# A change to a kernel

A Trainium2 kernel in Tile. Each change is traced through the code before it is run; then its result is given, and at the end why.

## The inputs

From the reference program:

~~~python
D_MODEL = 1024
BATCH = 1
SEQ = 2048
DEPTH = 1
CONV_WIDTH = D_MODEL
CONV_K = 3
N_Q_HEADS = 16
N_KV_HEADS = 4
HEAD_DIM = 64
ATTN_WIDTH = N_Q_HEADS * HEAD_DIM
KV_WIDTH = N_KV_HEADS * HEAD_DIM
WINDOW = 128
BLOCK = 128
N_BRANCHES = 2
EPS = 1e-6
NEG_INF = -1e30
IN_SIZES = (CONV_WIDTH, CONV_WIDTH, CONV_WIDTH, CONV_WIDTH,
            ATTN_WIDTH, KV_WIDTH, KV_WIDTH, ATTN_WIDTH,
            N_BRANCHES * D_MODEL)
IN_COLS = sum(IN_SIZES)
SPLIT_POINTS = tuple(int(c) for c in np.cumsum(IN_SIZES)[:-1])
kernel_name = "hybrid_shortconv_swa_sink_gated_block"
_drawn_inputs = setup_inputs
def setup_inputs(seed: int = 0) -> dict:
    key = jax.random.key(seed)
    ks = jax.random.split(key, 12)
    f32 = jnp.float32
    x = jax.random.normal(ks[0], (BATCH, SEQ, D_MODEL), f32)
    norm_g = 1.0 + 0.05 * jax.random.normal(ks[1], (DEPTH, D_MODEL), f32)
    w_in = jax.random.normal(ks[2], (DEPTH, D_MODEL, IN_COLS), f32) * D_MODEL ** -0.5
    conv_w = jax.random.normal(ks[3], (DEPTH, CONV_K, CONV_WIDTH), f32) * CONV_K ** -0.5
    q_norm_g = 1.0 + 0.05 * jax.random.normal(ks[4], (DEPTH, HEAD_DIM), f32)
    k_norm_g = 1.0 + 0.05 * jax.random.normal(ks[5], (DEPTH, HEAD_DIM), f32)
    sinks = 0.5 * jax.random.normal(ks[6], (DEPTH, N_Q_HEADS), f32)
    w_conv_out = jax.random.normal(ks[7], (DEPTH, CONV_WIDTH, D_MODEL), f32) * CONV_WIDTH ** -0.5
    w_attn_out = jax.random.normal(ks[8], (DEPTH, ATTN_WIDTH, D_MODEL), f32) * ATTN_WIDTH ** -0.5
    gate_b = 0.02 * jax.random.normal(ks[9], (DEPTH, N_BRANCHES * D_MODEL), f32)
    w_out = jax.random.normal(ks[10], (DEPTH, D_MODEL, D_MODEL), f32) * D_MODEL ** -0.5
    return {"x": x, "norm_g": norm_g, "w_in": w_in, "conv_w": conv_w,
            "q_norm_g": q_norm_g, "k_norm_g": k_norm_g, "sinks": sinks,
            "w_conv_out": w_conv_out, "w_attn_out": w_attn_out,
            "gate_b": gate_b, "w_out": w_out}
def setup_inputs(seed=0):
    import zlib
    import numpy as np
    out = dict(_drawn_inputs(seed))
    spreads = {}
    factors = {'q_norm_g': 8.0, 'k_norm_g': 8.0, 'sinks': 200.0, 'gate_b': 8.0}
    for name, (base, spread) in spreads.items():
        noise = np.random.default_rng([zlib.crc32(name.encode()), seed]).standard_normal(out[name].shape)
        drawn = base * np.exp(spread * noise) if base else spread * noise
        out[name] = __import__('jax').numpy.asarray(drawn.astype(out[name].dtype))
    for name, factor in factors.items():
        out[name] = (out[name] * factor).astype(out[name].dtype)
    return out
~~~

## The kernel

This version passes the check below. Parts that the changes do not touch are left out, as marked.

~~~python
from contextlib import ExitStack
import concourse.bass as bass
import concourse.tile as tile
from concourse import mybir
from concourse.masks import make_identity
from concourse._compat import with_exitstack
F32 = mybir.dt.float32
F32R = mybir.dt.float32r
I32 = mybir.dt.int32
AF = mybir.ActivationFunctionType
ALU = mybir.AluOpType
AX = mybir.AxisListType
P = 128
D = 1024
KC = D // P
T = 1024
H = 512
HB = H // P
NB = T // P
NH = 16
NKV = 4
G = NH // NKV
HD = 64
UC = 256
KP = KC // 2
EPS = 1e-6
NEG = -1e30
RSQRT_MAGIC = 0x5F3759DF
WARM = 10
Q_TWO = 0
WOVEN = 4
KV_BIG, W_FROM = 2, 8
W_LOADS = 0
KV_ORDER = 0
N_TAP, N_B = 3 * KC, 2 * KC
C_B, C_Q, C_K = N_TAP, N_TAP + N_B, N_TAP + N_B + 1
C_G = C_K + 1
C_S = C_G + KC
NC = C_S + NKV * 4
NC_WIDE = 96
COL_V, COL_B, COL_C, COL_Z = 0, 1024, 2048, 3072
COL_Q, COL_K, COL_VV, COL_ZA = 4096, 5120, 5376, 5632
COL_GA, COL_GB = 6656, 7680
COLS = {"q": COL_Q, "k": COL_K, "v": COL_VV, "b": COL_B, "ga": COL_GA, "gb": COL_GB, "z": COL_Z, "za": COL_ZA}
LH, UH = slice(0, HD), slice(HD, P)
QUADS = [slice(32 * k, 32 * k + 32) for k in range(4)]
TURN_WAIT = 3
V_, F_, B_, X_, L_, O_, S_ = 4, 2, 4, 9, 10, 13, 15
HALVES = (LH, UH)
FORMS = (1, 8, 5, 6, 2, 7, 3, 4)
Q_PARTS = [1, 4, 4, 0]
Q_SUMS = [8, 7, 6, 3]
ROOT = (1, 1, 1, 0)
BY_PE = [1, 1, 1, 0]
OP_X = [1, 1, 1, 7, 7, 7, 8, 11]
OP_P = [3, 2, 3, 4, 4, 4, 5, 6]
OP_L = [7, 8, 7, 7, 8, 7, 9, 7]
OP_R = [11, 13, 13, 14, 12, 14, 11, 14]
OP_F = [
    10, 15, 8, 12, 12, 18, 17, 19, 16, 16, 21, 22, 24, 22, 24, 24, 11, 15, 8, 11, 25, 23, 23, 25, 14,
    15, 19, 17, 29, 29, 29, 29]
OP_S = [15, 16, 16, 19, 21, 17, 23, 23, 20, 19, 22, 22, 27, 21, 23, 28]
OP_K = [11, 12, 18, 22, 8, 13, 20, 32, 15, 31, 26, 28, 39, 36]
# ... lines 64 to 67 left out
    "ga0+ga1 k q0 v q1 q2 cv0 q3 cv1 cv2 b0 cv3 ga3 b1 cv4 cv5 cv6 b2 cv7 gb1 b3 gb3 ga2 gb0 "
    "gb2 z0 z1 z2 z3 za0 za1 za2+za3 ya0+ya1 ya2+ya3 yb0+yb1 yb2+yb3")
STATS_AT = 115
ORDER = (1, 5, 6, 2, 7, 3, 4)
PAIR_PIECES = ((0, 0), (0, 1), (1, 0), (1, 1), (0, 2), (1, 2), (0, 3), (1, 3))
SUM_AT = {5: 0, 6: 1, 7: 2, 4: 3}
RAW_AT = {1: (0, 0), 2: (1, 0), 3: (1, 1)}
SET_AHEAD = 3
Z_AHEAD = 2
Y_AHEAD = 4
SET_STEP = 3
H_AT = (3, 15, 28, 80)
W_AT = [18, 30, 67, 84]
ADD_WAIT = 2
K_LOAD = 4
K_WAIT = 10
H_UP = 3
SUM_WAIT = 6
AT0 = [
    51, 56, 62, 66, 72, 78, 82, 87, 93, 99, 103, 108, 113, 119, 123, 127, 130, 135, 139, 142, 146, 149,
    153, 156, 160, 164, 167, 170, 174, 177, 181, 184]
AT1 = [
    41, 48, 56, 61, 67, 72, 75, 81, 84, 87, 90, 96, 99, 105, 109, 115, 119, 123, 126, 129, 132, 138,
    141, 144, 147, 150, 154, 157, 161, 164, 168, 174]
EVAC = {(0, 0): 3, (1, 1): 4, (0, 1): 5, (1, 0): 6}
@with_exitstack
def block_kernel(
    ctx: ExitStack,
    tc: tile.TileContext,
    x: bass.AP,
    xt: bass.AP,
    consts_in: bass.AP,
    wkv: bass.AP,
    w_in: bass.AP,
    w_conv_out: bass.AP,
    w_attn_out: bass.AP,
    w_out: bass.AP,
    out: bass.AP,
):
    nc = tc.nc
    S = x.shape[1]
    NT = S // T
    x2, out2, xt2, w_in2 = x[0], out[0], xt, w_in
    w_co, w_ao, w_o = w_conv_out, w_attn_out, w_out[0]
    consts = ctx.enter_context(tc.tile_pool(name="consts", bufs=1))
    oppool = ctx.enter_context(tc.tile_pool(name="oppool", bufs=28))
    wpool = ctx.enter_context(tc.tile_pool(name="wpool", bufs=8))
    rawpool = ctx.enter_context(tc.tile_pool(name="rawpool", bufs=4))
    big = ctx.enter_context(tc.tile_pool(name="big", bufs=19))
    upool = ctx.enter_context(tc.tile_pool(name="upool", bufs=2))
    small = ctx.enter_context(tc.tile_pool(name="small", bufs=12))
    ps_x = ctx.enter_context(tc.tile_pool(name="ps_x", bufs=2, space=bass.MemoryType.PSUM))
    ps_y = ctx.enter_context(tc.tile_pool(name="ps_y", bufs=1, space=bass.MemoryType.PSUM))
    ps_s = ctx.enter_context(tc.tile_pool(name="ps_s", bufs=1, space=bass.MemoryType.PSUM))
    ps_m = ctx.enter_context(tc.tile_pool(name="ps_m", bufs=3, space=bass.MemoryType.PSUM))
    dram = ctx.enter_context(tc.tile_pool(name="dram", bufs=1, space=bass.MemoryType.DRAM))
    def slot(shape, dt, name):
        return big.tile(shape, dt, tag="big", name=name)
    def optile(name, shape=(P, 2, H), dt=F32R):
        return oppool.tile(list(shape), dt, tag="op", name=name)
    def x_bank(name):
        return ps_x.tile([P, H], F32, tag="x", name=name)
    def mbank(name):
        return ps_m.tile([P, HB, P], F32, tag="m", name=name)
    ET = mybir.EngineType
    ctx.enter_context(tc.manual_schedule(
        engines={ET.PE, ET.Activation, ET.DVE, ET.Pool, ET.SP}))
    q2d = [[dram.tile([P, 2 * NB, 2, 2, HD], F32, name=f"q2d{t}_{j}") for j in range(NKV)]
           for t in range(NT)]
    kd = [dram.tile([NKV, P, 2, T], F32, name=f"kd{t}") for t in range(NT)]
    vd = dram.tile([NKV, HD, S // HD + 2, P], F32, name="vd")
    rkd = [None] + [dram.tile([NKV, 2 * NB, HD], F32, name=f"rkd{t}") for t in range(1, NT)]
    od = [dram.tile([KC, P, T], F32, name=f"od{t}") for t in range(NT)]
    ocd = [dram.tile([KC, P, T], F32, name=f"ocd{t}") for t in range(NT)]
    ycd = [dram.tile([KC, P, T], F32, name=f"ycd{t}") for t in range(NT)]
    hd = [None] + [dram.tile([KC, P, T], F32, name=f"hd{t}") for t in range(1, NT)]
    sd = {}
    for key in [(k, t) for t in range(NT) for k in "hca"][1:] + [("w", 0)]:
        sd[key] = dram.tile([4, KP, P, H], F32, name="sd" + "_".join(str(i) for i in key))
    yd = [dram.tile([KC, P, T], F32, name=f"yd{t}") for t in range(NT)]
    md = [dram.tile([KC, P, T], F32, name=f"md{t}") for t in range(NT)]
    gd = [[dram.tile([KC, P, T], F32, name=f"gd{t}_{i}") for i in range(2)] for t in range(NT)]
    def hs(q):
        return slice(q * H, (q + 1) * H)
    cols = consts.tile([P, NC_WIDE], F32, name="cols")[:, 0:NC]
# ... lines 153 to 156 left out
    seen = small.tile([P, 1], F32, tag="sx", bufs=3, name="seen")
    nc.scalar.activation(out=seen, in_=zf[:, 0:1], func=AF.Sqrt)
    ident = consts.tile([P, P], F32, name="ident")
    make_identity(nc, ident)
    ones = slot([P, P], F32, "ones")
    nc.gpsimd.memset(ones, 1.0)
    mask_f = slot([P, 2, HD], F32, "mask_f")
    for h in range(2):
        nc.gpsimd.affine_select(
            out=mask_f[:, h, :], in_=ones[:, 0:HD], pattern=[[1, HD]], compare_op=ALU.is_gt,
            fill=0.0, base=h * HD, channel_multiplier=-1)
    mask_i = consts.tile([P, HD], I32, name="mask_i")
    for h in range(2):
        nc.gpsimd.tensor_copy(mask_i[HALVES[h]], mask_f[HALVES[h], h, :])
    negc = consts.tile([P, HD], F32, name="negc")
    nc.gpsimd.memset(negc, NEG)
    sink_r = cols[:, C_S:NC].rearrange("p (j h c) -> p j h c", h=2, c=2)
    nsink_r = consts.tile([P, NKV, 2, 2], F32, name="nsink_r")
    gqk = consts.tile([P, 1], F32, name="gqk")
    hbias = consts.tile([P, 2 * KC], F32, name="hbias")
    def zero_prev():
        for j in range(NKV):
            nc.gpsimd.dma_start(vd[j, :, 0:2].rearrange("k n d -> k (n d)"), zf[LH, 0 : 2 * P])
    def prep_cols():
        nc.vector.tensor_scalar(
            out=gqk, in0=cols[:, C_Q : C_Q + 1], scalar1=cols[:, C_K : C_K + 1],
            scalar2=HD ** -0.5, op0=ALU.mult, op1=ALU.mult)
        nc.vector.tensor_scalar(
            out=hbias, in0=cols[:, C_B:C_Q], scalar1=0.5, scalar2=None, op0=ALU.mult)
        nc.vector.tensor_scalar(
            out=nsink_r, in0=sink_r, scalar1=-1.0, scalar2=None, op0=ALU.mult)
    def tap(i, c):
        return cols[:, i * KC + c : i * KC + c + 1]
    halo = consts.tile([P, KC, 2], F32, name="halo")
    class Woven:
        def __init__(self):
            self.steps, self.inside = [], False
        def one(self):
            if self.steps and not self.inside:
                self.inside = True
                self.steps.pop(0)()
                self.inside = False
        def chain(self, *steps):
            left = list(steps)
            def step():
                left.pop(0)()
            self.steps.extend([step] * len(steps))
            def upto():
                while left:
                    self.one()
            return upto
        def some(self, n):
            for _ in range(n):
                self.one()
        def __getattr__(self, name):
            f = getattr(nc.vector, name)
            def g(*args, **kw):
                r = f(*args, **kw)
                self.one()
                return r
            return g
    vec = Woven()
    def rsqrt(a, n, name, src, scale, then, root=False):
        r = small.tile([P, n], F32, tag="sm", name=f"{name}_r")
        t = small.tile([P, n], F32, tag="sm", name=f"{name}_t")
        ts, stt = nc.vector.tensor_scalar, nc.vector.scalar_tensor_tensor
        first = lambda: ts(out=a, in0=src, scalar1=scale, scalar2=EPS, op0=ALU.mult, op1=ALU.add)
        if root:
            def rooted():
                first()
                nc.scalar.activation(out=t, in_=a, func=AF.Sqrt)
# ... lines 228 to 240 left out
        return vec.chain(*steps, lambda: then(r))
    def split(hi, lo, src):
        nc.scalar.copy(hi, src)
        return vec.tensor_tensor(out=lo, in0=src, in1=hi.bitcast(F32), op=ALU.subtract)
    def add(o, a, b, eng=None):
        return (eng or vec).tensor_tensor(out=o, in0=a, in1=b, op=ALU.add)
    def sub(o, a, b, eng=None):
        return (eng or vec).tensor_tensor(out=o, in0=a, in1=b, op=ALU.subtract)
    def mul(o, a, b, eng=None):
        return (eng or vec).tensor_tensor(out=o, in0=a, in1=b, op=ALU.mult)
    plan, raws, ready, used, todo = [], {}, [], [0], []
    WRING, RAWS = 8, 4
    paired = set()
    live, rawlive = [0], [0]
    def load_half(i=None):
# ... lines 256 to 260 left out
        if kind == "R":
            raw = rawpool.tile([P, 2, H], F32, tag="raw", name=name)
# ... lines 263 to 266 left out
        else:
            raw = rawpool.tile([P, 2, KP, P], F32, tag="raw", name=name)
# ... lines 269 to 277 left out
    def ahead_loads():
        n = todo[0][0] if todo else len(ready)
        while len(raws) < min(2 * len(plan), 2 * n + 4) and rawlive[0] < RAWS:
            load_half()
    def wpair(name):
        return [wpool.tile([P, KP * UC], F32R, tag="w", name=f"{name}{i}") for i in "hl"]
    def pieces_of(n):
        kind, srcs, key = plan[n]
        name = "w" + "_".join(str(i) for i in key)
        w = {}
        def two(hi, lo, src):
            return (lambda: nc.scalar.copy(hi, src),
                    lambda: vec.tensor_tensor(
                        out=lo, in0=src, in1=hi.bitcast(F32), op=ALU.subtract))
        if kind == "R":
            return w, []
        if kind:
            def pair(h, m1, m2, nm):
                hi, lo = (v.rearrange("p (i j c) -> p i j c", i=2, c=P) for v in wpair(f"{name}_{nm}"))
                for i, m in enumerate((m1, m2)):
                    w[m] = (hi[:, i], lo[:, i])
                return two(hi, lo, raws[2 * n + h])
            if kind == "P":
                return w, [(2, 1, lambda h=h: pair(h, (h, 0), (h, 1), f"p{h}")) for h in range(2)]
            def single():
                if n in paired:
                    hl = [slot([P, KP, P], F32R, f"{name}_d{i}") for i in "hl"]
                else:
                    d = wpool.tile([P, 2, KP, P], F32R, tag="w", name=f"{name}_d")
                    hl = [d[:, 0], d[:, 1]]
                w[4] = tuple(hl)
                return two(*hl, raws[2 * n + 1][:, 1])
            def sums():
                ra, rb = raws[2 * n], raws[2 * n + 1]
                def f():
                    sub(ra[:, 0], ra[:, 0], rb[:, 0])
                    summed.append(vec.chain(
                        lambda: add(rb[:, 0], rb[:, 0], rb[:, 1]),
                        lambda: sub(rb[:, 1], rb[:, 1], ra[:, 0]),
                        lambda: sub(ra[:, 1], ra[:, 1], rb[:, 1])))
                return (lambda: None, f)
            summed = []
            def of_sums(*args):
                summed[0]()
                return pair(*args)
            def single_sums():
                hi, lo = single()
                _, f = sums()
                def g():
                    lo()
                    f()
                return hi, g
# ... lines 330 to 346 left out
    def piece():
        if not todo and (len(ready) > used[0] or not open_prep()):
            return None
        n, i, cost, last, f = todo[0]
        need = [2 * n + i] if plan[n][0] == "P" else [2 * n, 2 * n + 1][: 1 + min(i, 1)]
        if live[0] + cost > WRING or any(k not in raws for k in need):
            return None
        todo.pop(0)
        live[0] += cost
        rawlive[0] -= last
        return f()
    def force(n, m):
        while m not in ready[n]:
            ab = piece()
            assert ab is not None, (plan[n], m, live)
            for f in ab:
                f()
    def unit(key):
        n = used[0]
        assert plan[n][2] == key, (plan[n][2], key)
        while len(ready) <= n:
            open_prep()
        used[0] += 1
        return n
    Y0 = ps_y.tile([P, H], F32, tag="y", name="Y")
    USES = (({1, 2}, 2), ({5, 6}, 2), ({7, 3}, 2), ({4}, 1))
    done = {}
    B_AT = {(0, 0): 1, (1, 0): 2, (0, 1): 8, (1, 1): 3}
    def product(ps, u, n, ops, start):
        force(u, n)
        hi, lo = ready[u][n]
# ... lines 378 to 387 left out
    def spare(name):
        return consts.tile([P, H], F32, tag="s5", bufs=2, name=name)
    def flat_bank(name):
        return mbank(name).rearrange("p b q -> p (b q)")
    def sunit(key, ops, fin, two=False, other=False):
        u = unit(key)
        nm = "_".join(str(i) for i in key)
# ... lines 395 to 397 left out
        Y = flat_bank(f"Y{nm}") if other else Y0
# ... lines 399 to 427 left out
        nm = "_".join(str(i) for i in key)
# ... lines 429 to 464 left out
    def into(dst, val, vector=False):
        if isinstance(val, tuple):
            add(dst, *val)
        elif vector:
            vec.tensor_copy(dst, val)
        else:
            nc.scalar.copy(dst, val)
    def plain(val, name):
        if isinstance(val, tuple):
            t = slot([P, H], F32, name)
            add(t, *val)
            return t
        return val
    def x_load(t, b, eng):
        xt = optile(f"x{t}_{b}", (P, D), F32)
        r0 = t * T + b * P
        eng.dma_start(xt, x2[r0 : r0 + P, :])
        return xt
    def x_square(xt, ss, i, junk=None):
        nc.scalar.activation(out=xt if junk is None else junk, in_=xt, func=AF.Square, accum_out=ss[:, i : i + 1])
    def x_rsqrt(t, b0, n, ss, dst, root=False):
        ms = small.tile([P, n], F32, tag="sm", name=f"ms{t}_{b0}")
        return rsqrt(ms, n, f"hr{t}_{b0}", ss, 1.0 / D, lambda r: nc.vector.tensor_copy(dst, r), root)
    def x_roots(t, q, rs, pt=None):
        if pt is None:
            pt = mbank(f"ptr{t}_{q}")
        for b in range(HB):
            nc.tensor.transpose(pt[:, b, :], rs[:, b : b + 1].to_broadcast([P, P]), ident)
        rb = slot([P, H], F32, f"rb{t}_{q}")
        nc.scalar.copy(rb, pt.rearrange("p b q -> p (b q)"))
        return rb
    def gain(c):
        return cols[:, C_G + c : C_G + c + 1]
    def x_norm(h, c, rb):
        vec.scalar_tensor_tensor(
            out=h, in0=h, scalar=gain(c), in1=rb, op0=ALU.mult, op1=ALU.mult)
    def new_op(nm, m, j, ops):
        o = optile(f"op{nm}_{m}_{j}")
        ops.setdefault(m, {})[j] = o
        return o
    def op_split(t, m, j, src, ops):
        o = new_op(f"h{t}", m, j, ops)
        split(o[:, 0], o[:, 1], src)
    def raw_load(t, q, c, st):
        h = st["raw"][c, q] = slot([P, H], F32, f"h{t}_{q}_{c}")
        nc.gpsimd.dma_start(h, xt2[c * P : (c + 1) * P, t * T + q * H : t * T + (q + 1) * H])
    def norm_l(t, c, st):
        x_norm(st["raw"][c, 0], c, st["rb"][0])
    def third(c, st):
        raw = st["raw"]
        sub(raw[c - 1, 1], raw[c, 1], raw[c - 1, 1])
    def norm_r(t, c, st):
        x_norm(st["raw"][c, 1], c, st["rb"][1])
    def first_sum(j, st):
        raw = st["raw"]
        sub(raw[2 * j, 0], raw[2 * j, 1], raw[2 * j, 0])
    def second_sum(j, st):
        raw = st["raw"]
        sub(raw[2 * j, 0], raw[2 * j + 1, 1], raw[2 * j, 0])
    def last_sum(j, st, to=None):
        raw = st["raw"]
        o = st.setdefault("t4", {})[j] = raw[2 * j, 0] if to is None else to
        sub(o, raw[2 * j + 1, 0], raw[2 * j, 0])
    def form(t, m, j, st):
        raw = st["raw"]
        src = {8: (0, 1), 1: (0, 0), 2: (1, 0), 3: (1, 1), 5: (0, 0), 6: (0, 0), 7: (0, 1)}.get(m)
        op_split(t, m, j, raw[2 * j + src[0], src[1]] if src else st["t4"][j], st["ops"])
    tick = [0]
    at = {}
    def put(n, f):
        at.setdefault(max(n, tick[0] + 1), []).append(f)
    def later(f):
        put(tick[0] + 1, f)
    def run(gen):
        while True:
            tick[0] += 1
            if next(gen, gen) is gen:
                tick[0] -= 1
                return
            hi, lo = (piece() if tick[0] >= W_FROM else None) or (None, None)
            if hi:
                hi()
            fs = at.pop(tick[0], [])
            for f in fs[:3]:
                f()
            if lo:
                lo()
            for f in fs[3:]:
                f()
            ahead_loads()
            vec.some(WOVEN)
    def turn4(src, name):
        pt = mbank(name)
        for b in range(HB):
            nc.tensor.transpose(pt[:, b, :], src[:, b * P : (b + 1) * P], ident)
        return pt
    rtok = consts.tile([P, NB], F32, name="rtok")
    class KV:
        def __init__(self):
            self.banks, self.ss, self.nats = {}, {}, {}
        def squares(self, n):
            q, i = divmod(n, 2)
            if i == 0:
                self.ss[q] = small.tile([P, 4 * HB], F32, tag="ss", bufs=3, name=f"kss0_{q}")
# ... lines 569 to 579 left out
        def values(self, n):
            rooted[n // 2]()
            for b in (2 * n, 2 * n + 1):
# ... lines 583 to 586 left out
                vec.scalar_tensor_tensor(
                    out=v[:, :, 1], in0=src, scalar=r, in1=v[:, :, 0].bitcast(F32),
                    op0=ALU.mult, op1=ALU.subtract)
                for e, half in enumerate(HALVES):
                    nc.gpsimd.dma_start(
                        vd[:, :, 2 * (b + 1) + e].rearrange("j k d -> k j d"),
                        v[half].bitcast(F32).rearrange("p j l d -> p j (l d)"))
        def rms(self, q):
            ms = small.tile([P, 4 * HB], F32, tag="sm", name=f"k0_{q}_ms")
            rsqrt(ms, 4 * HB, f"k0_{q}", self.ss[q], 1.0 / HD, lambda r: self.scaled(q, r), True)
        def scaled(self, q, r):
            for n in range(2):
                nat = self.nats[2 * q + n].rearrange("p k (h d) -> p (k h) d", d=HD)
                mul(nat, nat, r[:, n * 8 : (n + 1) * 8].unsqueeze(2).to_broadcast([P, 8, HD]))
            for i in range(2):
                put(max(tick[0] + 1, KV_AT["b"][2 * q + i]), lambda i=i: self.back(i, q))
        def back(self, i, q):
            pt = mbank(f"pbk0_{i}_{q}")
            for b in range(HB):
                nat = self.nats[2 * q + b // 2]
                nc.tensor.transpose(pt[:, b, :], nat[:, b % 2, i * P : (i + 1) * P], ident)
            k_out(0, i, q, pt.rearrange("p b q -> p (b q)"))
    def k_out(t, i, q, src):
        nm = f"k{t}_{i}_{q}"
        hi, lo = slot([P, H], F32R, f"{nm}_h"), slot([P, H], F32R, f"{nm}_l")
        split(hi, lo, src)
        for e in range(2):
            for l, src in enumerate((hi, lo)):
                nc.gpsimd.dma_start(
                    kd[t][2 * i + e, :, l, hs(q)].rearrange("(o d) t -> d o t", d=HD),
                    src[HALVES[e]].bitcast(F32).unsqueeze(1).to_broadcast([HD, 2, H]))
    def head_square(pt, name):
        sq = pt.rearrange("p b q -> p (b q)")
        nc.scalar.activation(out=sq, in_=sq, func=AF.Square)
        return sq
    def head_reduce(sq, ss, n):
        vec.tensor_reduce(
            out=ss[:, n * 8 : (n + 1) * 8], in_=sq.rearrange("p (h d) -> p h d", d=HD), axis=AX.X, op=ALU.add)
    def head_rms(ss, name, then, root=False):
        ms = small.tile([P, 32], F32, tag="sm", name=f"{name}_ms")
        rsqrt(ms, 32, name, ss, 1.0 / HD, then, root)
    rqs = {}
    def squares_sum(a, name):
        got = small.tile([P, 32], F32, tag="sm", name=f"{name}_g")
        both = small.tile([P, 32], F32, tag="sm", name=f"{name}_b")
        av = a.rearrange("p (m s) -> p s m", s=2)
        for k in range(4):
            nc.scalar.copy(got[QUADS[k]], av[QUADS[k ^ 1], k % 2])
        return both, [
            lambda k=k: nc.vector.tensor_tensor(
                out=both[QUADS[k]], in0=av[QUADS[k], k % 2], in1=got[QUADS[k]], op=ALU.add)
            for k in range(4)]
    def fin_q(t, j):
        by_pe = t == 0 and BY_PE[j]
        ss = small.tile([P, 32 if by_pe else 64], F32, tag="ss" if by_pe else "ss4", bufs=3 if by_pe else 2, name=f"qss{t}_{j}")
        left = [4]
        def fin(i, q, val):
            nm = f"q{t}_{j}_{i}_{q}"
            qt = slot([P, H], F32, f"{nm}_t")
            into(qt, val)
            wait = Q_PARTS[j] if t == 0 else 0
            if wait:
                put(tick[0] + wait, lambda: parts(i, q, qt))
            else:
                parts(i, q, qt)
            def sums():
                if by_pe:
                    pt = turn4(qt, f"pt{nm}")
                else:
                    pt = mbank(f"pt{nm}")
                    vec.transpose(out=pt.rearrange("p b q -> p (b q)"), in_=qt)
                sq = head_square(pt, nm)
                put(tick[0] + 1, lambda: reduce(sq))
            def reduce(sq):
                if by_pe:
                    head_reduce(sq, ss, 2 * i + q)
                else:
                    n = 2 * i + q
                    vec.tensor_reduce(
                        out=ss[:, n * 16 : (n + 1) * 16], in_=sq.rearrange("p (h d) -> p h d", d=32),
                        axis=AX.X, op=ALU.add)
                left[0] -= 1
                if left[0] == 0:
                    put(tick[0] + 1, rms)
            put(tick[0] + 1 + (Q_SUMS[j] if t == 0 else TURN_WAIT), sums)
        def parts(i, q, qt):
            nm = f"q{t}_{j}_{i}_{q}"
            hi, lo = slot([P, H], F32R, f"{nm}_h"), slot([P, H], F32R, f"{nm}_l")
            nc.scalar.activation(out=hi, in_=qt, func=AF.Copy, scale=gqk)
            vec.scalar_tensor_tensor(
                out=lo, in0=qt, scalar=gqk, in1=hi.bitcast(F32), op0=ALU.mult, op1=ALU.subtract)
            for e in range(2):
                for half, src in ((LH, hi), (UH, lo)):
                    nc.gpsimd.dma_start(
                        q2d[t][j][half, q * 2 * HB : (q + 1) * 2 * HB, i, e, :],
                        src[HALVES[e]].bitcast(F32).rearrange("p (b x) -> p b x", x=HD))
        def rms():
            if by_pe:
                head_rms(ss, f"q{t}_{j}", by_query, t == 0 and ROOT[j])
            else:
                both, adds = squares_sum(ss, f"q{t}_{j}")
                vec.chain(*adds)
                head_rms(both, f"q{t}_{j}", by_query, t == 0 and ROOT[j])
        def by_query(r):
            rq = consts.tile([P, 2, HB, 2, 2], F32, tag="rq", bufs=4, name=f"rq{t}_{j}")
            if not by_pe:
                vec.tensor_copy(rq, r.rearrange("p (c q b h) -> p q b h c", c=2, q=2, h=2))
                rqs[t, j] = rq
                return
            rv = r.rearrange("p (c q b e) -> p q b c e", c=2, q=2, e=2)
            for e in range(2):
                for h in range(2):
                    vec.tensor_copy(rq[HALVES[e], :, :, h, :], rv[HALVES[h], :, :, :, e])
            rqs[t, j] = rq
        return fin
    def fin_k(t):
        ss = small.tile([P, 64], F32, tag="ss4", bufs=2, name=f"kss{t}")
# ... lines 704 to 708 left out
            def sums():
                pt = mbank(f"pt{nm}")
                vec.transpose(out=pt.rearrange("p b q -> p (b q)"), in_=kt)
                sq = head_square(pt, nm)
                put(tick[0] + 1, lambda: reduce(sq))
            def reduce(sq):
                kts[i, q] = kt
                n = 2 * i + q
                vec.tensor_reduce(
                    out=ss[:, n * 16 : (n + 1) * 16], in_=sq.rearrange("p (h d) -> p h d", d=32),
                    axis=AX.X, op=ALU.add)
                if len(kts) == 4:
                    put(tick[0] + 1, rms)
            put(tick[0] + 1, sums)
        def rms():
            both, adds = squares_sum(ss, f"k{t}")
            vec.chain(*adds)
            head_rms(both, f"k{t}", kept)
        def kept(r):
            rt = small.tile([P, 32], F32, tag="sm", name=f"k{t}_rt")
            vec.transpose(out=rt, in_=r)
            for a in range(4):
                e, s = divmod(a, 2)
                for i in range(2):
                    to = rkd[t][2 * i + e, :, s * 32 : (s + 1) * 32]
                    nc.gpsimd.dma_start(to, rt[32 * a + 16 * i : 32 * a + 16 * i + 16])
            for n, (i, q) in enumerate(kts):
                put(tick[0] + K_LOAD + n, lambda i=i, q=q: load(i, q))
                put(tick[0] + K_WAIT + 2 * n, lambda i=i, q=q: scaled(i, q))
        rows = {}
        def load(i, q):
            rb = rows[i, q] = slot([P, H], F32, f"k{t}_{i}_{q}_r")
            for e in range(2):
                src = rkd[t][2 * i + e, q * NB : (q + 1) * NB].rearrange("n x -> (n x)")
                nc.gpsimd.dma_start(rb[HALVES[e]], src.unsqueeze(0).to_broadcast([HD, H]))
        def scaled(i, q):
            kt = kts[i, q]
            mul(kt, kt, rows[i, q])
            k_out(t, i, q, kt)
        return fin
    def fin_v(t):
        def fin(i, q, val):
# ... lines 751 to 753 left out
            def turn():
                pt = turn4(vt, f"pt{nm}")
                hb = (t * NB + q * HB + 1) * 2
                for e in range(2):
                    v = slot([P, HB, 2, HD], F32R, f"{nm}_{e}")
                    split(v[:, :, 0], v[:, :, 1], pt[:, :, HALVES[e]])
                    for n, half in enumerate(HALVES):
                        to = vd[2 * i + e, :, hb : hb + 2 * HB].rearrange(
                            "k (b n) d -> k b n d", n=2)[:, :, n]
                        nc.gpsimd.dma_start(
                            to, v[half].bitcast(F32).rearrange("p b l d -> p b (l d)"))
            put(tick[0] + 1, turn)
        return fin
    lows = [consts.tile([P, 2, 2 * P], F32R, name=f"lows{i}") for i in range(2)]
# ... lines 768 to 770 left out
        nm = f"{t}_{j}_{b}"
# ... lines 772 to 791 left out
    def att_load_v(t, j, b):
        v2 = slot([P, 4, P], F32R, f"v2_{t}_{j}_{b}")
        hb = (t * NB + b) * 2
        v4 = v2.bitcast(F32).rearrange("p n d -> p (n d)")
        src = vd[j, :, hb : hb + 4].rearrange("k n d -> k (n d)")
        nc.sync.dma_start(v4[UH], src)
        pairs = src[:, 0 : 2 * P].unsqueeze(1).to_broadcast([HD, 2, 2 * P])
        (rows, _, cols_) = pairs.ap
        pairs = bass.AP(pairs.tensor, pairs.offset, [rows, [P, 2], cols_])
        nc.sync.dma_start(v4[LH].rearrange("p (i x) -> p i x", i=2), pairs)
        return v2
    def att_scores(t, j, b, ld):
        first = t * NB + b == 0
        nm = f"{t}_{j}_{b}"
        q2, kq, kz = ld
        rv = rqs[t, j][:, b // HB, b % HB]
        sp = ps_s.tile([P, 2, 2, 2 * P], F32, tag="s", name=f"s{nm}")
# ... lines 809 to 824 left out
        st = small.tile([P, 6, G], F32, tag="st", name=f"st{nm}")
# ... lines 826 to 832 left out
    def att_exp(t, j, b, got):
        sg, st, rv = got
        nc.scalar.activation(out=st[:, 3], in_=st[:, 2], func=AF.Exp)
        p = slot([P, G, P], F32, f"p{t}_{j}_{b}")
        for i in range(G):
            nc.scalar.activation(
                out=p[:, i, :], in_=sg[:, i, HD : 3 * HD], func=AF.Exp, bias=st[:, 1, i : i + 1],
                scale=rv[:, i // 2, i % 2 : i % 2 + 1], accum_out=st[:, 4, i : i + 1])
        return p, st
    def att_norm(got):
        p, st = got
        add(st[:, 5], st[:, 4], st[:, 3])
        vec.reciprocal(out=st[:, 0], in_=st[:, 5])
        mul(p, p, st[:, 0].unsqueeze(2).to_broadcast([P, G, P]))
        return p
    def att_flip(t, j, b, p):
        nm = f"{t}_{j}_{b}"
        f = slot([P, G * P], F32, f"f{nm}")
        vec.transpose(out=f, in_=p.rearrange("p g (b r) -> p b g r", r=32))
        fd = dram.tile([P, G * P], F32, name=f"fd{nm}")
        nc.gpsimd.dma_start(fd, f)
        return fd
    def att_back(t, j, b, fd):
        x = slot([P, G, P], F32, f"x{t}_{j}_{b}")
        src = fd.rearrange("(a r) (b x) -> b r a x", a=4, b=4)
        for k in range(4):
            nc.gpsimd.dma_start(x[QUADS[k]], src[k])
        return x
    def att_turn(t, j, b, pt):
        nm = f"{t}_{j}_{b}"
        xh, xl = slot([P, G, P], F32R, f"xh{nm}"), slot([P, G, P], F32R, f"xl{nm}")
        y = slot([P, G, P], F32R, f"yp{nm}")
        nc.scalar.copy(xh, pt)
        nc.scalar.copy(y[LH], pt[UH])
        return pt, xh, xl, y
# ... lines 868 to 870 left out
        def keep(dst, src, prev):
            sg = 1 if prev else -1
            d4 = dst.rearrange("p (e s) (g q) -> p e s g q", s=2, q=32)
            s4 = src.rearrange("p (e s) (g q) -> p e s g q", s=2, q=32)
            nc.gpsimd.affine_select(
                out=d4, in_=s4, pattern=[[0, 2], [-32 * sg, 2], [0, G], [-sg, 32]],
                compare_op=ALU.is_gt if prev else ALU.is_ge, fill=0.0, base=0,
                channel_multiplier=sg)
# ... lines 879 to 883 left out
    def att_values(t, j, b, pcv, v2):
        xh, xl, y = pcv
        po = mbank(f"po{t}_{j}_{b}").rearrange("p g q -> p (g q)")
        for h in range(2):
            cs = slice(h * 2 * P, (h + 1) * 2 * P)
            for n, (kind, xx) in enumerate(((2 + h, xh), (h, y), (2 + h, xl))):
                nc.tensor.matmul(
                    po[:, cs], lhsT=v2[:, kind, :], rhs=xx[:, :, h * HD : (h + 1) * HD],
                    start=h == 0 and n == 0, stop=n == 2, skip_group_check=h == 1)
        return po
    def att_out(t, j, b, po):
        pov = po.rearrange("p (h e s c q) -> p h e s c q", h=2, e=2, s=2, c=2)
        o = slot([P, 2, 2, P], F32, f"o{t}_{j}_{b}")
        for e in range(2):
            nc.scalar.copy(o[:, :, e].rearrange("p c (h s q) -> p h s c q", h=2, s=2), pov[:, :, e])
        return o
    def att_sum(t, j, b, o):
        to = od[t][2 * j : 2 * j + 2, :, b * P : (b + 1) * P].rearrange(
            "c (e d) q -> d (c e) q", d=HD)
        nc.sync.dma_start(to, o[LH].rearrange("p c e q -> p (c e) q"))
        put(tick[0] + ADD_WAIT, lambda: nc.gpsimd.dma_start(
            to, o[UH].rearrange("p c e q -> p (c e) q"), accum_op=ALU.add))
    def fin_cv(t, k, ys):
        u = upool.tile([P, 2 * H + 2], F32, tag="u", name=f"u{t}_{k}")
        halves = [u[:, 2 : 2 + H], u[:, 2 + H :]]
        hold = {}
        def fin(i, q, val):
            if (i, q) == (0, 0):
                nc.scalar.copy(halves[0], val)
            elif (i, q) == (1, 1):
                hold["v"] = plain(val, f"vr{t}_{k}")
            elif (i, q) == (0, 1):
                mul(halves[1], val, hold["v"])
            else:
                mul(halves[0], val, halves[0])
                put(tick[0] + 1, edge)
        def edge():
            if t == 0:
                vec.memset(u[:, 0:2], 0.0)
            else:
                nc.scalar.copy(u[:, 0:2], halo[:, k, :])
            if t + 1 < NT:
                nc.scalar.copy(halo[:, k, :], u[:, 2 * H :])
            for h in range(2):
                y = ys[k, h] = slot([P, H], F32, f"y{t}_{k}_{h}")
                nc.scalar.activation(out=y, in_=u[:, h * H : h * H + H], func=AF.Copy, scale=tap(0, k))
            put(tick[0] + 1, lambda: taps(0))
            put(tick[0] + 2, lambda: taps(1))
        def taps(h):
            y = ys[k, h]
            for i in (1, 2):
                vec.scalar_tensor_tensor(
                    out=y, in0=u[:, h * H + i : h * H + i + H], scalar=tap(i, k), in1=y,
                    op0=ALU.mult, op1=ALU.add)
        return fin
    def fin_b(t, j, ys):
        def fin(i, q, val):
            k = 2 * j + i
            b = plain(val, f"b{t}_{k}_{q}")
            y = ys.pop((k, q))
            mul(y, b, y)
            nc.sync.dma_start(yd[t][k, :, hs(q)], y)
        return fin
    def fin_g(t, w, j):
        def fin(i, q, val):
            k = 2 * j + i
            th = slot([P, H], F32, f"th{t}_{w}_{k}_{q}")
            def act(src):
                nc.scalar.activation(
                    out=th, in_=src, func=AF.Tanh, bias=hbias[:, w * KC + k : w * KC + k + 1], scale=0.5)
                nc.sync.dma_start(gd[t][w][k, :, hs(q)], th)
            if isinstance(val, tuple):
                add(th, *val)
                put(tick[0] + 1, lambda: act(th))
            else:
                act(val)
        return fin
    def sums_of(key, j, r, eng, n0=None):
        def first():
            sub(r[0, 0], r[0, 1], r[0, 0])
            eng.dma_start(sd[key][0, j], r[0, 0])
            sub(r[0, 1], r[1, 1], r[0, 1])
            eng.dma_start(sd[key][2, j], r[0, 1])
        def second():
            sub(r[1, 1], r[1, 1], r[0, 0])
            eng.dma_start(sd[key][1, j], r[1, 1])
            sub(r[1, 0], r[1, 0], r[1, 1])
            eng.dma_start(sd[key][3, j], r[1, 0])
        if n0 is not None:
            put(n0, first)
            put(n0 + 1, second)
        return second, first
    def raw_of(key):
        k, t = key
        if k == "w":
            return w_o.rearrange("(j p r) t -> p j r t", p=2, r=P)
        return {"h": hd, "c": ycd, "a": ocd}[k][t].rearrange("(j p) r t -> p j r t", p=2)
    def load_set(key, n0, ops):
        nm = "_".join(str(i) for i in key)
        raw = raw_of(key)
        for idx, m in enumerate(ORDER):
            for jj in range(2):
# ... lines 986 to 988 left out
                else:
                    p, q = RAW_AT[m]
                    src = raw[p, js, :, hs(q)]
                got = []
                def ld(m=m, jj=jj, src=src, got=got):
                    if jj == 0:
                        pair = upool.tile([P, 2 * H + 2], F32, tag="u", name=f"in{nm}_{m}_{jj}")
                        got.extend(pair[:, hs(i)] for i in range(2))
                        nc.sync.dma_start(
                            pair[:, 0 : 2 * H].rearrange("p (j x) -> p j x", j=2),
                            src.rearrange("j p x -> p j x"))
                    else:
                        for i in range(2):
                            got.append(slot([P, H], F32, f"in{nm}_{m}_{jj}_{i}"))
                            nc.sync.dma_start(got[i], src[i])
                def put_in(i, m=m, jj=jj, got=got):
                    o = new_op(nm, m, 2 * jj + i, ops)
                    split(o[:, 0], o[:, 1], got[i])
                n = n0 + SET_STEP * idx + 2 + jj
                put(n - SET_AHEAD, ld)
                for i in range(2):
                    put(n, lambda i=i, f=put_in: f(i))
    def fin_z(t, j, src, nm, key, to, at_of, eng):
        got, left = {}, [4]
        second, first = sums_of(key, j, got, eng)
        steps = [lambda: put(tick[0] + 1 + SUM_WAIT, second), lambda: put(tick[0] + 1, first)]
        def load(i, q):
            o = got[i, q] = slot([P, H], F32, f"{nm}in{t}_{j}_{i}_{q}")
            nc.sync.dma_start(o, src(2 * j + i, q))
        for (i, q), e in EVAC.items():
            put(at_of(e) - Z_AHEAD, lambda i=i, q=q: load(i, q))
        def fin(i, q, val):
            k = 2 * j + i
            s = slot([P, H], F32, f"{nm}s{t}_{k}_{q}")
            def gate(a):
                nc.scalar.activation(out=s, in_=a, func=AF.Silu)
                put(tick[0] + 1, last)
            def last():
                o = got[i, q]
                mul(o, o, s)
                if (i, q) != (0, 1):
                    later(lambda: eng.dma_start(to[k, :, hs(q)], o))
                left[0] -= 1
                if left[0] < 2:
                    steps[left[0]]()
            if isinstance(val, tuple):
                add(s, *val)
                put(tick[0] + 1, lambda: gate(s))
            else:
                gate(val)
        return fin
    def fin_y(t, w, j, at_of):
        th = {}
        nm = "ya" if w == 0 else "yb"
        def get(i, q):
            k = 2 * j + i
            th[i, q] = slot([P, H], F32, f"th{nm}{t}_{k}_{q}")
            nc.sync.dma_start(th[i, q], gd[t][w][k, :, hs(q)])
        for (i, q), e in EVAC.items():
            put(at_of(e) - Y_AHEAD, lambda i=i, q=q: get(i, q))
        def fin(i, q, val):
            k = 2 * j + i
            m = th[i, q]
            val = plain(val, f"{nm}p{t}_{k}_{q}")
            vec.scalar_tensor_tensor(
                out=m, in0=m, scalar=1.0, in1=val, op0=ALU.add, op1=ALU.mult)
            if w:
                nc.gpsimd.dma_start(md[t][k, :, hs(q)], m, accum_op=ALU.add)
            else:
                later(lambda: nc.sync.dma_start(md[t][k, :, hs(q)], m))
        return fin
    def fin_o(n):
        xrs = {}
        def rows_of(i):
            return slice((2 * n + i) * P, (2 * n + i + 1) * P)
        def get(i, q):
            xr = xrs[i, q] = slot([P, H], F32, f"xr{n}_{i}_{q}")
            nc.sync.dma_start(xr, x2[rows_of(i), hs(q)])
        def fin(i, q, val):
            o = plain(val, f"o{n}_{i}_{q}")
            xr = xrs[i, q]
            vec.scalar_tensor_tensor(
                out=xr, in0=o, scalar=0.5, in1=xr, op0=ALU.mult, op1=ALU.add)
            nc.sync.dma_start(out2[rows_of(i), hs(q)], xr)
        return fin, get
    def w_prep(n0):
        for j in range(KP):
            r = {}
            def ld(j=j, r=r):
                for p in range(2):
                    for q in range(2):
                        r[p, q] = slot([P, H], F32, f"wo_{j}_{p}_{q}")
                        c = 2 * j + p
                        nc.gpsimd.dma_start(r[p, q], w_o[c * P : (c + 1) * P, hs(q)])
            put(n0 + W_AT[j], ld)
            sums_of(("w", 0), j, r, nc.gpsimd, n0 + W_AT[j] + 4)
    def h_stats(t, n0):
        st = x_state(t)
        xs, rt, seen_ = st["x"], {}, {}
        def ld(b):
            xs[b] = upool.tile([P, 2 * H + 2], F32, tag="u", name=f"x{t}_{b}")[:, 0:D]
            r0 = t * T + b * P
            nc.gpsimd.dma_start(xs[b], x2[r0 : r0 + P, :])
        def square(b):
            if b % 2 == 0:
                st["ss"][b] = small.tile([P, 2], F32, tag="sx", bufs=3, name=f"ss{t}_{b}")
            x_square(xs[b], st["ss"][b - b % 2], b % 2)
        def norm(b0):
            q, i = divmod(b0, HB)
            if i == 0:
                rt[q] = small.tile([P, HB], F32, tag="sr", bufs=2, name=f"rt{t}_{q}")
            seen_[b0] = x_rsqrt(t, b0, 2, st["ss"][b0], rt[q][:, i : i + 2])
# ... lines 1101 to 1107 left out
    def h_prep(t, n0):
        st = x_state(t)
        rb = {}
        def roots(q):
            if q == 0:
                rb["banks"] = ps_s.tile([P, 2, HB, P], F32, tag="s", name=f"ptr{t}")
            rb[q] = x_roots(t, q, st["rt"][q], rb["banks"][:, q])
        for q in range(2):
            put(n0 + H_AT[0] + q, lambda q=q: roots(q))
        for j in range(KP):
            r = {}
            def ld(q, j=j, r=r):
                if j < H_UP and q == 0:
                    for p in range(2):
                        two = upool.tile([P, 2 * H + 2], F32, tag="u", name=f"h{t}_{2 * j + p}")
                        for k in range(2):
                            r[p, k] = two[:, hs(k)]
                for p in range(2):
                    if j >= H_UP:
                        r[p, q] = slot([P, H], F32, f"h{t}_{q}_{2 * j + p}")
                    c = 2 * j + p
                    nc.gpsimd.dma_start(
                        r[p, q], xt2[c * P : (c + 1) * P, t * T + q * H : t * T + (q + 1) * H])
            def norm(q, j=j, r=r):
                for p in range(2):
                    x_norm(r[p, q], 2 * j + p, rb[q])
                    if (p, q) != (0, 1):
                        nc.gpsimd.dma_start(hd[t][2 * j + p, :, hs(q)], r[p, q])
            n = n0 + 1 + H_AT[j]
            for q in range(2):
# ... lines 1138 to 1140 left out
    def both(a, b):
        for _ in a:
            yield
            next(b)
            yield
    NJ = KC // 2
    for t in range(NT):
        def s(key, *srcs):
            plan.append(("S", srcs, key))
        def at_(key, c0):
            s(key, (w_in2, c0), (w_in2, c0 + P))
# ... lines 1152 to 1177 left out
    def x_state(t):
        return state.setdefault(t, {"raw": {}, "ops": {}, "x": {}, "ss": {}})
# ... lines 1180 to 1182 left out
    FIRST_X = {(0, 0): (1,), (0, 1): (2, 3), (1, 0): (4,), (1, 1): (5,), (2, 0): (6,), (2, 1): (7,)}
    def xt_load(c, q):
        if c not in xts:
            xts[c] = optile(f"xt{c}", (P, T), F32)
        h = raw[c, q] = xts[c][:, hs(q)]
        nc.sync.dma_start(h, xt2[c * P : (c + 1) * P, hs(q)])
# ... lines 1189 to 1193 left out
    def plain_op(c, q):
        o = new_op("p", B_AT[c % 2, q], c // 2, plain_ops)
        h = raw[c, q]
        nc.scalar.activation(out=o[:, 0], in_=h, func=AF.Copy, scale=gain(c))
        vec.scalar_tensor_tensor(
            out=o[:, 1], in0=h, scalar=gain(c), in1=o[:, 0].bitcast(F32),
            op0=ALU.mult, op1=ALU.subtract)
# ... lines 1201 to 1220 left out
    def first_w(n):
        if n == W_LOADS:
            for _ in range(2):
                load_half()
    def rows(q):
        for b in range(q * HB, (q + 1) * HB):
            xs[b] = x_load(0, b, nc.sync)
# ... lines 1228 to 1234 left out
    def stats(q, i0):
        if i0 == 0:
            st["ss"][q] = small.tile([P, HB], F32, tag="sx", bufs=3, name=f"ss0_{q}")
        for i in range(i0, i0 + 2):
            x_square(xs[q * HB + i], st["ss"][q], i)
    rooted = {}
    def roots(q):
        rooted[q] = x_rsqrt(0, q * HB, HB, st["ss"][q], rtok[:, q * HB : (q + 1) * HB], True)
    def turned(q):
        rooted[q]()
        if q == 0:
            rooted["banks"] = ps_s.tile([P, 2, HB, P], F32, tag="s", name="ptr0")
        st.setdefault("rb", {})[q] = x_roots(
            0, q, rtok[:, q * HB : (q + 1) * HB], rooted["banks"][:, q])
    def t4(j):
        last_sum(j, st, slot([P, H], F32, f"t4_{j}"))
# ... lines 1251 to 1256 left out
        put(OP_P[c], lambda c=c: plain_op(c, 1))
    for c in (0, 2, 4, 6, 1, 3, 5, 7):
        put(OP_L[c], lambda c=c: norm_l(0, c, st))
    def forms(i):
        for j in range(KP):
            put(OP_F[KP * i + j], lambda j=j: form(0, FORMS[i], j, st))
    def each(i, f):
        for j in range(KP):
            put(OP_S[KP * i + j], lambda j=j: f(j))
    def rights(p):
        for j in range(KP):
            put(OP_R[2 * j + p], lambda c=2 * j + p: norm_r(0, c, st))
# ... lines 1269 to 1282 left out
    KV_AT = {"p": OP_K[:4], "v": OP_K[4:8], "r": OP_K[8:10], "b": OP_K[10:]}
# ... lines 1284 to 1290 left out
    def bank_of(b):
        if b == 0:
            return Y0
        if b in (2, 3):
            return x_bank(f"kv{b}")
        if b in (1, 4, 5):
            return mbank(f"kv{b}").rearrange("p b q -> p (b q)")
        if b % 2 == 0:
            halves[b] = ps_s.tile([P, 2, H], F32, tag="s", name=f"kv{b}")
        return halves[b - b % 2][:, b % 2]
    first = [(range(HB), (c,), False) for c in range(KC)]
# ... lines 1302 to 1311 left out
            def step(k, f, got=got):
                def g():
                    got[k] = f(got)
                return g
# ... lines 1316 to 1327 left out
    def paired_units(units):
        (ka, oa, fa), (kb, ob, fb) = units
        run(both(sunit(ka, oa, fa), sunit(kb, ob, fb, other=True)))
# ... lines 1331 to 1394 left out
    def by_chunk(a):
        return a.reshape(-1, P).T
    def twice(a):
        return np.concatenate([a.reshape(HD, 1)] * 2)
    def branch(a):
        return a.reshape(KP, 2, P, -1, P).transpose(3, 2, 1, 0, 4).reshape(-1, P, KC * P)
# ... lines 1401 to 1407 left out
def kernel(**inputs):
# ... lines 1409 to 1414 left out
    for name, a in _layout(_np, **{k: _np.asarray(v) for k, v in inputs.items()}).items():
        a = _np.ascontiguousarray(a)
        arrays[f"in_{name}"] = a
        args.append(nc.dram_tensor(f"in_{name}", a.shape, mybir.dt.from_np(a.dtype), kind="ExternalInput").ap())
    args.append(nc.dram_tensor("out_0", arrays["in_x"].shape, F32, kind="ExternalOutput").ap())
# ... lines 1420 to 1424 left out
~~~

## The check

Each version is built for the chip and then run in the instruction-level simulator with its race detector on. The run must end, and the outputs must be finite and agree with the reference within bounds. A version can fail by a data race, a semaphore race, a deadlock, NaN or inf, wrong values, a read of memory that it has not written, or a refusal by the build. The simulator fills memory that was never written with NaN and refuses most reads of bytes that still belong to an earlier tile. Tile gives a tile its slot at its first write; tiles of one tag take their slots in the order in which the code first writes them, while other ready work may be reordered; a deadlock over slots is found when the kernel is built. The race detector takes semaphore waits and drains, with what follows from them, as order. Queue order serves between TensorE's matmuls and transposes, except in the row-tile case below; on another engine it does not order a compute instruction's write after an earlier compute instruction's read, whatever the distance. It also counts as data races, when nothing orders them, two engines on one PSUM bank and 32-partition quadrant, reads included; two matmuls from different row tiles of one tiling mode into one bank and quadrant; and two Pool instructions in which different Q7 cores both read or both write the same 16 partitions, the cores being counted from each operand's start partition. A wait on an engine's compute instruction covers its earlier compute instructions. Most reads of SBUF or PSUM bytes last written under another tensor's name are refused, padding included.

## Change 1, to the kernel above

~~~diff
--- before.py
+++ after.py
@@ -83,6 +83,7 @@
 K_WAIT = 10
 H_UP = 3
 SUM_WAIT = 6
+PAIR_WAIT = 4
 AT0 = [
     51, 56, 62, 66, 72, 78, 82, 87, 93, 99, 103, 108, 113, 119, 123, 127, 130, 135, 139, 142, 146, 149,
     153, 156, 160, 164, 167, 170, 174, 177, 181, 184]
@@ -609,12 +610,18 @@
     def k_out(t, i, q, src):
         nm = f"k{t}_{i}_{q}"
         hi, lo = slot([P, H], F32R, f"{nm}_h"), slot([P, H], F32R, f"{nm}_l")
-        split(hi, lo, src)
-        for e in range(2):
-            for l, src in enumerate((hi, lo)):
-                nc.gpsimd.dma_start(
-                    kd[t][2 * i + e, :, l, hs(q)].rearrange("(o d) t -> d o t", d=HD),
-                    src[HALVES[e]].bitcast(F32).unsqueeze(1).to_broadcast([HD, 2, H]))
+        nc.scalar.copy(hi, src)
+        def rest():
+            sub(lo, src, hi.bitcast(F32))
+            for e in range(2):
+                for l, part in enumerate((hi, lo)):
+                    nc.gpsimd.dma_start(
+                        kd[t][2 * i + e, :, l, hs(q)].rearrange("(o d) t -> d o t", d=HD),
+                        part[HALVES[e]].bitcast(F32).unsqueeze(1).to_broadcast([HD, 2, H]))
+        if t:
+            later(rest)
+        else:
+            rest()
     def head_square(pt, name):
         sq = pt.rearrange("p b q -> p (b q)")
         nc.scalar.activation(out=sq, in_=sq, func=AF.Square)
@@ -644,7 +651,7 @@
             nm = f"q{t}_{j}_{i}_{q}"
             qt = slot([P, H], F32, f"{nm}_t")
             into(qt, val)
-            wait = Q_PARTS[j] if t == 0 else 0
+            wait = Q_PARTS[j] if t == 0 else int(isinstance(val, tuple))
             if wait:
                 put(tick[0] + wait, lambda: parts(i, q, qt))
             else:
@@ -1011,7 +1018,8 @@
     def fin_z(t, j, src, nm, key, to, at_of, eng):
         got, left = {}, [4]
         second, first = sums_of(key, j, got, eng)
-        steps = [lambda: put(tick[0] + 1 + SUM_WAIT, second), lambda: put(tick[0] + 1, first)]
+        wait = PAIR_WAIT if nm == "za" and j > 1 else SUM_WAIT
+        steps = [lambda: put(tick[0] + 1 + wait, second), lambda: put(tick[0] + 1, first)]
         def load(i, q):
             o = got[i, q] = slot([P, H], F32, f"{nm}in{t}_{j}_{i}_{q}")
             nc.sync.dma_start(o, src(2 * j + i, q))
~~~

### Trace

1. The diff, hunk by hunk.
 - `PAIR_WAIT = 4`: a new constant, an integer count of ticks.
 - `k_out`: `split` becomes `nc.scalar.copy(hi, src)` plus a closure `rest`, which holds the `sub` into `lo` and four DMAs into `kd[t]`. It runs one tick later when `t` is nonzero. It touches tag `big` (19 slots) and DRAM `kd`.
 - `fin_q`: for t > 0 with a tuple `val`, `parts` moves one tick later. It touches tag `big` and `q2d`.
 - `fin_z`: for `za` with j > 1, `second` is put 1 + 4 ticks after the fourth product instead of 1 + 6. It touches the `got` tiles and `sd`.

2. `k_out` at t = 0. The old order was copy, subtract, DMAs. The new order is `nc.scalar.copy(hi, src)`, then `rest()` at once, whose `sub(lo, src, hi.bitcast(F32))` goes through `vec.tensor_tensor` with the same operands as `split` used. The source is PSUM bank `pt` and both reads still happen inside the call, so no bank lives longer. VectorE takes one PSUM input (`src`) and one SBUF input (`hi`), within the one-PSUM-input rule. The instruction stream is unchanged here.

3. Could `rest` read the wrong `src`? The old loop rebound `src` to hi or lo. Had that survived inside a nested function, `src` would be local and unbound at the `sub`. The diff names the loop variable `part`, so `src` stays the enclosing argument. `hi`, `lo`, `i`, `q` and `t` are locals of one `k_out` call, so two pending closures do not share them.

4. `k_out` at t = 1. `scaled(i, q)` does `mul(kt, kt, rows[i, q])` and then calls `k_out(t, i, q, kt)`. The source is an SBUF tile from tag `big`, not PSUM. Does anything write `kt` in the extra tick? The printed accesses are the transpose in `sums` (earlier), the multiply, the copy into `hi` and `rest`; each (i, q) is scaled once. The bytes stay the scaled ones until `rest` reads them, and as a tile with a pending reader `kt` keeps its slot.

5. When does `rest` run against the reader of `kd[1]`? Counting one tick per product and seven per unit (an estimate, since `sunit` is partly omitted), `ga0+ga1` takes ticks 1 to 14 and `k` 15 to 21. Its last result is near 21, `sums` 22, `reduce` 23, `rms` 24. The chain of about a dozen steps drains at four or more a tick, so `kept` falls near 26 to 28. `put(tick[0] + K_WAIT + 2 * n, ...)` gives scaled at about 36, 38, 40, 42, and `rest` at 37, 39, 41, 43.

6. The first attention block has `AT1[0] = 41`, and block (j=0, b=0) needs only the piece i = 0, q = 0. `EVAC` gives (0, 0) the lowest number, 3, so it is likely n = 0, in DRAM order near 37. Pieces with q = 1 or i = 1 serve later blocks; the fifth entry of `AT1` is 67. Is 41 the tick of the load, or is the load some ticks before it? The `attention` lines and `att_load` are omitted. A bound exists from another side: `att_scores` reads `rqs[t, j]` in Python, and q0 (22 to 28) has `sums` at 32, `rms` at 34 and `by_query` about 37. The load probably sits near 38 to 41, so the one-tick delay seems to fit, with a margin of a few ticks at most.

7. Slots of `big` in the extra tick. Before, `kt`, `hi` and `lo` were live together at `scaled`. Now `kt` and `hi` cross one tick and `lo` is first written in `rest`. Only one k piece is pending at a time, because scaled calls are two ticks apart and `rest` is one. Around tick 37 the printed holders are four `kt`, up to four rows, `hi`, `lo`, and v tiles (turn near 36): about 13. By 41 two k pieces have gone while `qt` tiles of q1 arrive. The total cannot be formed exactly because the attention tiles are partly omitted, but the growth is at most two slots for one tick, offset by `lo` coming later.

8. `fin_q` at t = 1. A tuple `val` is first added into `qt` by `into`, so the deferred `parts` holds no PSUM bank. `parts` reads `qt` and `gqk`. Is `qt` still alive? `sums` is put at `tick + 1 + TURN_WAIT`, that is +4, and reads `qt`, so its lifetime already reached past +1. `hi` and `lo` are written one tick later and are live no longer than before. Does `sums` change `qt`? It transposes into `pt` and squares `pt` in place, never `qt`. The lambda captures `i, q, qt`, all of one `fin` call.

9. `q2d` order. A q0 piece with a tuple `val` is written one tick later, at about 29 at the latest. The rsqrt that any score needs begins at 34. Any load placed after the statistics therefore follows the writes.

10. `fin_z`, `nm == "za"`, j in {2, 3}. `left` runs 4, 3, 2, 1, 0: at 1 `first` is put at +1, at 0 `second` at +5. Can `second` overtake `first`? The fourth decrement is no earlier than the third, so `second` is at least four ticks behind `first`. By `EVAC` order (0,0), (1,1), (0,1), (1,0), `first` finds all three inputs it uses.

11. Does the earlier `second` overwrite something still to be stored? It rewrites `got[1, 1]` and `got[1, 0]`. Their plain stores come from `later`, at +1 after each multiply, so they are in the code before +5. `first` also reads `r[1, 1]` before `second` rewrites it. Tile orders the subtraction behind a DMA still reading those tiles. `sd[key][0..3]` keeps four writers to distinct indices. `second` earlier frees tiles sooner and writes `sd` before the `ya` set loads, which only widens that margin; `load_set` is partly omitted.

12. Engine neighbours. On ScalarE `hi` is written as before. The delayed `sub` on VectorE reads two full-height tiles starting at partition 0, so the quadrants match. DMAs stay on the gpsimd queue, each waiting on its producer through Tile. No new matmul or PSUM access appears.

13. Weighing: no fault is established. The riskiest new access is the delayed `kd[1]` write against the first attention load; what speaks for it is `put(tick[0] + K_WAIT + 2 * n, ...)` near 36 plus one, likely ahead of that load by a margin of some ticks. Should that margin be overdrawn, the read of unwritten DRAM would come first (G); a slot deadlock (D) is the next candidate. The forecast is a pass.

Verdict before the run: it passes the check (chance of passing: 77 in 100).

### Result

The version passed the check. It also gave the right result on a Trainium2 chip.

## Why change 1 passed

A near version deadlocked:

~~~text
DeadlockException: Deadlock detected!
Tile wya_0_2_dh_7808 (needed by I-7810, InstTensorCopy from kernel.py::290) is waiting for a slot of tag 'big' of pool 'big' (bufs=19); all of that tag's slots are held by inc_0_4_1_0_7738, inc_0_4_1_1_7740, rb1_0_6289, rb1_1_6327, thya0_0_0_7689, thya0_0_1_7792, thya0_1_1_7743, thya0_2_0_7714, thya0_3_1_7763, wya_0_0_dh_7439, wya_0_0_dl_7440, wya_0_1_dh_7498, wya_0_1_dl_7499, zain0_2_0_0_7359, zain0_2_1_0_7537, zain0_2_1_1_7423, zain0_3_0_0_7389, zain0_3_1_0_7570, zain0_3_1_1_7442.
If the tiles on a line above must be live at the same time, raise bufs= for their tag or give some of them another tag.
[cut]
~~~

From that version to this one:

~~~diff
--- before.py
+++ after.py
@@ -84,5 +84,5 @@
 H_UP = 3
 SUM_WAIT = 6
-PAIR_WAIT = 10
+PAIR_WAIT = 4
 AT0 = [
     51, 56, 62, 66, 72, 78, 82, 87, 93, 99, 103, 108, 113, 119, 123, 127, 130, 135, 139, 142, 146, 149,
~~~

The tight place is tag `big` (19 slots) where `za2+za3` hands over to `ya0+ya1`. In `fin_z`, `first` uses up `got[0, 1]`, but `got[0, 0]`, `got[1, 1]` and `got[1, 0]` stay held until `second` has subtracted and stored. Both units of the pair finish close together, so six slots wait on two `second` calls. The line that sets this is `wait = PAIR_WAIT if nm == "za" and j > 1 else SUM_WAIT` with `PAIR_WAIT = 4`: `second` is put 5 ticks after the fourth product.

The near version differs only in `PAIR_WAIT = 10`, so 11 ticks. Its message lists 19 holders: six `zain0_2`/`zain0_3` tiles, exactly those three per unit, five `thya0`, four `wya_0` halves, two `inc_0_4_1`, two `rb1`. The one waiting is `wya_0_2_dh`, the `slot` that `single()` takes for a unit in `paired`. Likely `second` then stood in the code behind that copy, so the six slots could not come free first.

The message gives all slots of the tag held when another is needed; that deadlocks when none of them can come free first. The kernel before the change waited 7 ticks there through `SUM_WAIT = 6`; 5 releases sooner still.

The trace in hindsight. The forecast was right. Step 11 came nearest: "`second` earlier frees tiles sooner" is the effect that matters, but it was used for the margin before the `ya` loads, not for the 19 slots of `big`; step 13 then placed the riskiest access elsewhere. Step 11 probably names the wrong reader: the message holds `inc_0_4_1` tiles, the c set, at `ya0+ya1`, so what `za` stores in `sd` is most likely read by the later `yb` set loads, though the calls are left out. Step 10's 5 ticks and its gap of at least four recount correctly. Steps 5, 6, 7 and 9 rest on estimated ticks and on left-out attention lines, and step 7's "about 13" is a guess. The pass settles the doubts in steps 6, 7 and 13 for this build, without confirming their tick numbers. The slots at `za2+za3` into `ya0+ya1` were not counted.

To carry over. When a change moves the step that last reads tiles of a shared tag, list which tiles stay held until that step, and count them with what the next unit takes from the same tag, here the `single()` halves of paired weights.
